# A change to a kernel

A Trainium2 kernel in raw Bass. Each change is traced through the code before it is run; then its result is given, and at the end why.

## The inputs

From the reference program:

~~~python
D_MODEL = 1024
BATCH = 1
SEQ = 2048
DEPTH = 1
DEC_BATCH = 8
DEC_SEQ = 4
PAST_LEN = 2048
PAGE_SIZE = 128
HEAD_DIM = 64
N_ATTN_HEADS = 8
ATTN_WIDTH = N_ATTN_HEADS * HEAD_DIM
CONV_WIDTH = D_MODEL - ATTN_WIDTH
CONV_KERNEL = 31
CONV_HIST = CONV_KERNEL - 1
IN_WIDTH = 3 * ATTN_WIDTH + 2 * CONV_WIDTH
DILATED_PATTERNS = ((128, 1), (512, 4), (2048, 16))
WINDOW_MAX = max(w for w, _ in DILATED_PATTERNS)
NUM_BUCKETS = 32
MAX_DISTANCE = WINDOW_MAX
D_FF = 4 * D_MODEL
N_MOD = 6
EPS = 1e-6
kernel_name = "hybrid_dilated_attn_conformer_conv_step"
_drawn_inputs = setup_inputs
def setup_inputs(seed: int = 0) -> dict:
    key = jax.random.key(seed)
    ks = jax.random.split(key, 24)
    f32 = jnp.float32
    winc = min(WINDOW_MAX, PAST_LEN)
    nrm = lambda k, shape, s: s * jax.random.normal(k, shape, f32)
    return {
        "x_prompt": nrm(ks[0], (BATCH, SEQ, D_MODEL), 1.0),
        "x_sample": nrm(ks[1], (DEC_BATCH, DEC_SEQ, D_MODEL), 1.0),
        "cache_k": nrm(ks[2], (DEPTH, DEC_BATCH, winc, N_ATTN_HEADS, HEAD_DIM), 1.0),
        "cache_v": nrm(ks[3], (DEPTH, DEC_BATCH, winc, N_ATTN_HEADS, HEAD_DIM), 1.0),
        "state_conv": nrm(ks[4], (DEPTH, DEC_BATCH, CONV_HIST, CONV_WIDTH), 0.5),
        "c_prompt": nrm(ks[5], (BATCH, D_MODEL), 1.0),
        "c_sample": nrm(ks[6], (DEC_BATCH, D_MODEL), 1.0),
        "rel_bias": nrm(ks[7], (NUM_BUCKETS, N_ATTN_HEADS), 0.5),
        "norm1_g": 1.0 + nrm(ks[8], (DEPTH, D_MODEL), 0.02),
        "norm2_g": 1.0 + nrm(ks[9], (DEPTH, D_MODEL), 0.02),
        "w_ada": nrm(ks[10], (DEPTH, D_MODEL, N_MOD * D_MODEL), 0.5 * D_MODEL ** -0.5),
        "b_ada": nrm(ks[11], (DEPTH, N_MOD * D_MODEL), 0.02),
        "w_in": nrm(ks[12], (DEPTH, D_MODEL, IN_WIDTH), D_MODEL ** -0.5),
        "q_norm_g": 1.0 + nrm(ks[13], (DEPTH, HEAD_DIM), 0.02),
        "k_norm_g": 1.0 + nrm(ks[14], (DEPTH, HEAD_DIM), 0.02),
        "conv_dw": nrm(ks[15], (DEPTH, CONV_KERNEL, CONV_WIDTH), CONV_KERNEL ** -0.5),
        "conv_dw_b": nrm(ks[16], (DEPTH, CONV_WIDTH), 0.02),
        "conv_ln_g": 1.0 + nrm(ks[17], (DEPTH, CONV_WIDTH), 0.02),
        "conv_ln_b": nrm(ks[18], (DEPTH, CONV_WIDTH), 0.02),
        "w_pw2": nrm(ks[19], (DEPTH, CONV_WIDTH, CONV_WIDTH), CONV_WIDTH ** -0.5),
        "w_o": nrm(ks[20], (DEPTH, D_MODEL, D_MODEL), D_MODEL ** -0.5),
        "w_ff1": nrm(ks[21], (DEPTH, D_MODEL, D_FF), D_MODEL ** -0.5),
        "w_ff2": nrm(ks[22], (DEPTH, D_FF, D_MODEL), D_FF ** -0.5),
    }
def setup_inputs(seed=0):
    import zlib
    import numpy as np
    out = dict(_drawn_inputs(seed))
    spreads = {}
    factors = {'rel_bias': 4.233,
     'norm1_g': 2.864,
     'norm2_g': 6.217,
     'q_norm_g': 30.769,
     'k_norm_g': 8.587,
     'conv_dw_b': 8.0,
     'conv_ln_g': 27.521,
     'conv_ln_b': 70.684}
    for name, (base, spread) in spreads.items():
        noise = np.random.default_rng([zlib.crc32(name.encode()), seed]).standard_normal(out[name].shape)
        drawn = base * np.exp(spread * noise) if base else spread * noise
        out[name] = jnp.asarray(drawn.astype(out[name].dtype))
    for name, factor in factors.items():
        out[name] = (out[name] * factor).astype(out[name].dtype)
    return out
~~~

## The kernel

This version passes the check below. Parts that the changes do not touch are left out, as marked.

~~~python
from contextlib import ExitStack
import numpy as np
import concourse.bass as bass
from concourse import mybir
F32 = mybir.dt.float32
F32R = mybir.dt.float32r
U32 = mybir.dt.uint32
I32 = mybir.dt.int32
ALU = mybir.AluOpType
ACT = mybir.ActivationFunctionType
AX = mybir.AxisListType
P = 128
# ... lines 13 to 16 left out
DB, DS = 8, 4
NS = DB * DS
WINC = 2048
H, DH = 8, 64
AW = H * DH
# ... lines 22 to 25 left out
IN_W = 3 * AW + 2 * CW
FF = 4 * D
NMOD = 6 * D
NB = 128
# ... lines 30 to 84 left out
def build(nc, I, O):
# ... lines 86 to 94 left out
    acc_d = dram("acc_d", (3, SEQ, AW))
    st_d = dram("st_d", (3, SEQ, 2 * H))
    os_d = dram("os_d", (NS, AW))
# ... lines 98 to 101 left out
    with whole:
# ... lines 103 to 112 left out
        ident = keep("ident", [P, P])
# ... lines 114 to 122 left out
        def copy_cache(eng, n):
            b = n // 2
            for name, out in ((("cache_k", "new_k_sample"), ("cache_v", "new_v_sample"))[n % 2],):
                src = I[name][0, b].rearrange("r h d -> (r h d)")[DS * AW:WINC * AW]
                dst = O[out][0, b].rearrange("r h d -> (r h d)")[0:(WINC - DS) * AW]
                eng.dma_start(dst.rearrange("(a n) -> a n", a=16), src.rearrange("(a n) -> a n", a=16)).then_inc(copied, 16)
        class Chain:
            def __init__(self, eng, s):
                self.eng, self.s, self.n, self.last = eng, s, 0, 0
            def __call__(self, ins):
                self.n += 1
                ins.then_inc(self.s, 1)
                self.eng.wait_ge(self.s, self.n)
# ... lines 136 to 139 left out
            def need(self, n):
                if n > 0:
                    self.eng.wait_ge(self.s, n)
# ... lines 143 to 150 left out
        with ExitStack() as st:
            def sb(name, shape, dt=F32):
                return st.enter_context(nc.sbuf_tensor(name, shape, dt))
# ... lines 154 to 197 left out
            with nc.Block() as block:
                @block.gpsimd
                def _(pool):
                    pool.memset(ident[:], 0.0).then_inc(id_zero, 1)
                    pool.wait_ge(id_zero, 1)
                    pool.affine_select(out=ident[:], in_=ident[:], compare_op=ALU.not_equal, fill=1.0, base=0,
# ... lines 204 to 206 left out
                def _(sp):
                    sp.dma_start(c_sb[8:9, :], I["c_prompt"]).then_inc(c_in, 16)
                    sp.dma_start(c_sb[0:8, :], I["c_sample"]).then_inc(c_in, 16)
                    w_view = I["w_ada"][0].rearrange("(k p) n -> p k n", p=P)
# ... lines 211 to 218 left out
                def _(act):
                    small = [(vecs[V_N1:V_N1 + 8, :], I["norm1_g"][0].rearrange("(k p) -> k p", p=P)),
                             (vecs[V_N2:V_N2 + 8, :], I["norm2_g"][0].rearrange("(k p) -> k p", p=P)),
                             (vecs[V_CB:V_CB + 4, :], I["conv_dw_b"][0].rearrange("(k p) -> k p", p=P)),
                             (vecs[V_LG:V_LG + 4, :], I["conv_ln_g"][0].rearrange("(k p) -> k p", p=P)),
                             (vecs[V_LB:V_LB + 4, :], I["conv_ln_b"][0].rearrange("(k p) -> k p", p=P)),
                             (taps[:], I["conv_dw"][0].rearrange("j (k p) -> (j k) p", p=P)),
                             (rel33[0:BUCKETS, :], I["rel_bias"]),
                             (hotP[:], I["hot_p"]), (hotS[:], I["hot_s"]), (outS[:], I["out_s"]),
                             (ownT[:], I["own_t"]), (selT[:], I["sel_t"])]
                    for t in range(2):
                        small.append((relS[64 * t:64 * t + 32, :], I["rel_bias"]))
                        small.append((relS[64 * t + 32:64 * t + 64, :], I["rel_bias"]))
                    small.append((b_rows[:], I["b_ada"].to_broadcast([9, NMOD])))
# ... lines 233 to 237 left out
                    for i in range(NT + 1):
# ... lines 239 to 241 left out
                        src = I["x_prompt"][0, i * P:(i + 1) * P, :] if i < NT else I["x_sample"].rearrange("b t d -> (b t) d")
# ... lines 243 to 263 left out
                def _(pe):
                    pe.wait_ge(id_done, 1)
                    pe.wait_ge(silu_done, 1)
                    for k in range(KT):
                        mm = pe.transpose(cT_ps[:, k * 9:(k + 1) * 9], silu_c[:, k * P:(k + 1) * P], ident[0:9, 0:9])
                    mm.then_inc(cT_pe, 1)
                    pe.wait_ge(small_in, 16 * (SMALL + 2))
                    pe.transpose(vec_ps[:, 0:V_ALL], vecs[:], ident[0:V_ALL, 0:V_ALL])
                    pe.transpose(vec_ps[:, 128:128 + TAPS * CC], taps[:], ident[0:TAPS * CC, 0:TAPS * CC]).then_inc(vec_pe, 1)
                    pe.wait_ge(cT_done, 1)
                    def tables(g):
# ... lines 275 to 277 left out
                        if g < 3 * H:
                            h, p = divmod(g, 3)
# ... lines 280 to 303 left out
                    for j in range(M_ALL):
                        c0 = M_SRC[j // 8] * D + (j % 8) * P
                        mm = pe.transpose(modT_ps[:, j * 9:(j + 1) * 9], mod[:, c0:c0 + P], ident[0:9, 0:9])
                    mm.then_inc(modT_pe, 1)
                @block.vector
                def _(v):
# ... lines 310 to 325 left out
                    def table_copy(g):
                        v.wait_ge(tb_pe, g + 1)
                        if g < 3 * H:
                            h, p = divmod(g, 3)
# ... lines 330 to 358 left out
        def projection(tag, col0, ncols, body):
            st = ExitStack()
            with st:
                def sb(name, shape, dt=F32):
                    return st.enter_context(nc.sbuf_tensor(tag + name, shape, dt))
                def ps(name, shape, dt=F32):
                    return st.enter_context(nc.psum_tensor(tag + name, shape, dt))
                def sm(name):
                    return sem(tag + name)
# ... lines 368 to 378 left out
                w_ld = [sm("w_ld0"), sm("w_ld1")]
                w_hid, w_lod = sm("w_hi_done"), sm("w_lo_done")
                x_ld = [sm("x_ld0"), sm("x_ld1")]
                x_nrmd, xt_pe, h_done, hi_done, lo_done = sm("x_nrm_done"), sm("xt_pe"), sm("h_done"), sm("hi_done"), sm("lo_done")
                z_pe, hv = sm("z_pe"), sm("hv")
                def load_w(sp):
                    for k in range(KT):
                        if k >= 2:
                            sp.wait_ge(w_lod, k - 1)
                        sp.dma_start(w_raw[:, k % 2], I["w_in"][0, k * P:(k + 1) * P, col0:col0 + ncols]).then_inc(w_ld[k % 2], 16)
                def load_x(sp, i):
                    if i >= 2:
                        sp.wait_ge(x_nrmd, i - 1)
                    src = I["x_prompt"][0, i * P:(i + 1) * P, :] if i < NT else I["x_sample"].rearrange("b t d -> (b t) d")
                    sp.dma_start(x_in[0:rows_of(i), i % 2], src).then_inc(x_ld[i % 2], 16)
                def split_w_hi(act):
                    for k in range(KT):
                        act.wait_ge(w_ld[k % 2], 16 * (k // 2 + 1))
                        act.activation(w_hi[:, k], w_raw[:, k % 2], ACT.Copy).then_inc(w_hid, 1)
# ... lines 398 to 401 left out
                def norm_x(act, i):
# ... lines 403 to 406 left out
                    act.activation(x_nrm[0:n], x_in[0:n, i % 2], ACT.Copy, scale=rstd1[0:n, i:i + 1]).then_inc(x_nrmd, 1)
                def turn_x(pe, i):
# ... lines 409 to 412 left out
                    for k in range(KT):
                        mm = pe.transpose(xt_ps[:, k, 0:n], x_nrm[0:n, k * P:(k + 1) * P], ident[0:n, 0:n])
# ... lines 415 to 423 left out
                def modulate_sample(v, step):
                    v.wait_ge(xt_pe, NT + 1)
                    v.wait_ge(lo_done, NT)
                    for k in range(KT):
                        view = h_full[:, k, 0:NS].rearrange("p (b t) -> p b t", t=DS)
                        step(v.tensor_tensor(view, xt_ps[:, k, 0:NS].rearrange("p (b t) -> p b t", t=DS),
                                             gain1[:, k, 0:DB].unsqueeze(2).to_broadcast([P, DB, DS]), ALU.mult))
                        ins = v.tensor_tensor(view, view, modT[:, M_SH1 + k, 0:DB].unsqueeze(2).to_broadcast([P, DB, DS]), ALU.add)
                    ins.then_inc(h_done, 1)
                def split_hi(act, i):
# ... lines 434 to 437 left out
                    act.activation(h_hi[:, i % 2, :, 0:n], h_full[:, :, 0:n], ACT.Copy).then_inc(hi_done, 1)
# ... lines 439 to 445 left out
                def products(pe, i, bank_free):
                    n = rows_of(i)
                    pe.wait_ge(lo_done, i + 1)
                    for c in range(NC):
# ... lines 450 to 453 left out
                        for k in range(KT):
# ... lines 455 to 457 left out
                            cols = slice(c * 512, (c + 1) * 512)
# ... lines 459 to 462 left out
                body(dict(sb=sb, ps=ps, sm=sm, z_ps=z_ps, z_pe=z_pe, hv=hv, load_w=load_w, load_x=load_x,
# ... lines 464 to 467 left out
        with conv:
            gluT = conv.enter_context(nc.sbuf_tensor("gluT", [P, CC, HIST + SEQ], F32))
            gluS = conv.enter_context(nc.sbuf_tensor("gluS", [P, CC, DB, HIST + DS], F32))
# ... lines 471 to 492 left out
            def values_and_gates(f):
                sm = f["sm"]
                v_sb = f["sb"]("v_sb", [P, 2, AW])
# ... lines 496 to 499 left out
                v_done, gate_done, glu_done = sm("v_done"), sm("gate_done"), sm("glu_done")
                g_pe, g_out, v_out = sm("g_pe"), sm("g_out"), [stored["v_out0"], stored["v_out1"]]
                dw_done, dw_out = sm("dw_done"), sm("dw_out")
                tail_out, hist_in, hist_pe, hist_cp = stored["tail_out"], sm("hist_in"), sm("hist_pe"), sm("hist_cp")
                z_ps, z_pe = f["z_ps"], f["z_pe"]
                with nc.Block() as block:
                    @block.sync
                    def _(sp):
                        f["load_x"](sp, 0)
                        f["load_x"](sp, 1)
                        sp.dma_start(hist[:], I["state_conv"][0].rearrange("(a b) t c -> (b t) a c", a=2)).then_inc(hist_in, 16)
                        f["load_w"](sp)
                        sp.dma_start(O["new_conv_sample"][0, :, 0:HIST - DS, :], I["state_conv"][0, :, DS:HIST, :]).then_inc(tail_out, 16)
                        for i in range(NT + 1):
# ... lines 514 to 519 left out
                            else:
                                for b in range(DB):
# ... lines 522 to 529 left out
                        for b in range(DB):
# ... lines 531 to 534 left out
                        sp.wait_ge(tail_out, 16 * (2 + DB))
                        sp.wait_ge(v_out[0], 16 * (8 + DB))
# ... lines 537 to 544 left out
                    def _(act):
# ... lines 546 to 550 left out
                        for i in range(NT + 1):
# ... lines 552 to 561 left out
                            act.activation(v_sb[0:n, i % 2], z_ps[(3 * i) % 4][0:n], ACT.Copy).then_inc(v_done, 1)
# ... lines 563 to 601 left out
                    def _(pe):
                        def turn_glu(i):
# ... lines 604 to 607 left out
                            for c in range(CC):
                                mm = pe.transpose(g_ps[:, c, 0:n], glu[0:n, i % 2, c * P:(c + 1) * P], ident[0:n, 0:n])
# ... lines 610 to 612 left out
                        for a in range(2):
                            if a == 1:
                                pe.wait_ge(hist_cp, 1)
                            for c in range(CC):
                                mm = pe.transpose(g_ps[:, c, 0:120], hist[:, a, c * P:(c + 1) * P], ident[0:120, 0:120])
# ... lines 618 to 626 left out
            projection("vu_", 2 * AW, AW + 2 * CW, values_and_gates)
            end_stage()
            def queries_and_keys(f):
                sm = f["sm"]
                raw = f["sb"]("raw", [P, 2, 2 * AW])
                sqr = f["sb"]("sqr", [P, 2 * AW])
                nrm = f["sb"]("nrm", [P, 2, 2 * AW])
# ... lines 634 to 640 left out
                gain_in, gain_set, raw_done, rs_done = sm("gain_in"), sm("gain_set"), sm("raw_done"), sm("rs_done")
                nrm_half, nrm_done, t_pe, t_done = sm("nrm_half"), sm("nrm_done"), sm("t_pe"), sm("t_done")
                k_out, t_out = [stored["k_out0"], stored["k_out1"]], [sm("t_out0"), sm("t_out1")]
                dw_done, dw_out = sm("dw_done"), sm("dw_out")
                z_ps, z_pe = f["z_ps"], f["z_pe"]
                with nc.Block() as block:
                    @block.sync
                    def _(sp):
                        f["load_x"](sp, 0)
                        f["load_x"](sp, 1)
                        sp.dma_start(gains[:, 0, :], I["q_norm_g"].to_broadcast([P, DH])).then_inc(gain_in, 16)
                        sp.dma_start(gains[:, 1, :], I["k_norm_g"].to_broadcast([P, DH])).then_inc(gain_in, 16)
# ... lines 653 to 662 left out
                        sp.wait_ge(k_out[0], 16 * (8 + DB))
# ... lines 664 to 667 left out
                    def _(pool):
                        heads = lambda ap: ap.rearrange("p (s h d) -> p s h d", s=2, d=DH)
                        def norm_qk(i):
# ... lines 671 to 684 left out
                            if i < NT:
                                pool.dma_start(O["new_k_prompt"][0, 0, i * P:(i + 1) * P].rearrange("t h d -> t (h d)"),
                                               nrm[:, i % 2, AW:]).then_inc(k_out[i % 2], 16)
                            else:
                                for b in range(DB):
                                    pool.dma_start(O["new_k_sample"][0, b, WINC - DS:WINC].rearrange("t h d -> t (h d)"),
                                                   nrm[DS * b:DS * b + DS, i % 2, AW:]).then_inc(k_out[i % 2], 16)
# ... lines 692 to 699 left out
                    def _(act):
                        def turned(i):
# ... lines 702 to 704 left out
                            for s in range(2):
                                act.wait_ge(t_pe, 2 * i + s + 1)
                                ins = act.activation(qkT[:, i % 2, s, :, 0:n], t_ps[:, s, :, 0:n], ACT.Copy)
# ... lines 708 to 716 left out
                        for i in range(NT + 1):
# ... lines 718 to 726 left out
                            for s in range(2):
                                act.wait_ge(z_pe, 2 * i + s + 1)
                                act.activation(raw[0:n, i % 2, s * AW:(s + 1) * AW], z_ps[(2 * i + s) % 4][0:n], ACT.Copy)
                                if i >= 1 and s == 0:
                                    act.wait_ge(rs_done, i)
                                ins = act.activation(sqr[0:n, s * AW:(s + 1) * AW], z_ps[(2 * i + s) % 4][0:n], ACT.Square)
# ... lines 733 to 770 left out
                    def _(pe):
                        def turn_qk(i):
# ... lines 773 to 776 left out
                            for s in range(2):
                                for c in range(4):
                                    mm = pe.transpose(t_ps[:, s, c, 0:n], nrm[0:n, i % 2, (4 * s + c) * P:(4 * s + c + 1) * P], ident[0:n, 0:n])
# ... lines 780 to 789 left out
            projection("qk_", 0, 2 * AW, queries_and_keys)
            end_stage()
        with ExitStack() as st:
            def sb(name, shape, dt=F32):
                return st.enter_context(nc.sbuf_tensor("pa_" + name, shape, dt))
            def ps(name, shape, dt=F32):
                return st.enter_context(nc.psum_tensor("pa_" + name, shape, dt))
            def sm(name):
                return sem("pa_" + name)
            PAIRS = H // 2
# ... lines 800 to 805 left out
            probT = sb("probT", [P, 3, 2, 2 * NB])
            o_sb = sb("o_sb", [P, 2, NT, P])
            stat = sb("stat", [P, 3, NT, 2, H])
            s_bank = [[ps(f"s_ps{hh}{i}", [P, 512]) for i in range(2)] for hh in range(2)]
            t_ps = [ps(f"t_ps{i}", [P, 2, 2 * NB]) for i in range(2)]
            o_ps = [ps(f"o_ps{i}", [P, 2, P]) for i in range(2)]
            bias_in, pair_in = sm("bias_in"), [sm("pair_in0"), sm("pair_in1")]
            s_pe, s_done, e_done, t_pe, tv_done, ta_done, o_pe, o_done = (
                sm(x) for x in ("s_pe", "s_done", "e_done", "t_pe", "tv_done", "ta_done", "o_pe", "o_done"))
            o_out, st_out = [sm("o_out0"), sm("o_out1")], sm("st_out")
            units = [(hp, p, t) for hp in range(PAIRS) for p in range(3) for t in range(NT)]
            N = len(units)
            def s_ps(u, hh):
# ... lines 819 to 821 left out
            def turned(eng, u):
                if by_act(u):
                    eng.wait_ge(ta_done, u // 4 + 1)
                else:
                    eng.wait_ge(tv_done, u + 1 - u // 4)
# ... lines 827 to 829 left out
            def tokens(p, t, prev):
                d, nb = blocks(p)
                r, n = divmod(t, nb)
                first, count = (n - prev) * NB * d + r, (1 + prev) * NB
                return slice(first, first + (count - 1) * d + 1, d)
# ... lines 835 to 847 left out
            with nc.Block() as block:
                @block.sync
                def _(sp):
                    def load_pair(hp):
# ... lines 852 to 856 left out
                        rows = O["new_v_prompt"][0, 0].rearrange("t h d -> t (h d)")[:, hp * P:(hp + 1) * P]
                        for p in range(3):
                            for src, dst in by_block(rows, p, vp[:, b, p]):
# ... lines 860 to 865 left out
                    for q in range(3 * PAIRS):
                        hp, p = divmod(q, 3)
# ... lines 868 to 886 left out
                def _(pe):
                    def scores(u):
                        hp, p, t = units[u]
                        b, prev = hp % 2, has_prev(p, t)
                        if u % (3 * NT) == 0:
                            pe.wait_ge(pair_in[b], 16 * 8 * (hp // 2 + 1))
                        for hh in range(2):
                            if u >= 2:
                                pe.wait_ge(s_done, 2 * (u - 2) + hh + 1)
                            part = slice(hh * DH, hh * DH + DH)
                            pe.matmul(s_ps(u, hh)[:, 0:(1 + prev) * NB], qT[part, b, tokens(p, t, 0)], kT[part, b, tokens(p, t, prev)],
                                      start=True, stop=True).then_inc(s_pe, 1)
                    def turn(u):
                        prev = has_prev(*units[u][1:3])
# ... lines 901 to 903 left out
                        for hh in range(2):
                            for j in range(1 + prev):
                                mm = pe.transpose(t_ps[u % 2][:, hh, j * NB:(j + 1) * NB], prob[:, u % 4, hh, j * NB:(j + 1) * NB], ident[:])
                        mm.then_inc(t_pe, 1)
                    def weigh(u):
                        hp, p, t = units[u]
# ... lines 910 to 913 left out
                        for hh in range(2):
                            for j in range(1 + prev):
                                mm = pe.matmul(o_ps[u % 2][:, hh], probT[:, u % 3, hh, j * NB:(j + 1) * NB],
                                               vp[:, hp % 2, p, t - prev + j, :], start=j == 0, stop=j == prev)
                        mm.then_inc(o_pe, 1)
                    for u in range(N + 5):
                        if u < N:
                            scores(u)
# ... lines 922 to 925 left out
                def copy_turned(eng, u, copy, done):
                    cols = slice(0, (1 + has_prev(*units[u][1:3])) * NB)
                    eng.wait_ge(t_pe, u + 1)
                    if u >= 3:
                        eng.wait_ge(o_pe, u - 2)
                    copy(probT[:, u % 3, :, cols], t_ps[u % 2][:, :, cols]).then_inc(done, 1)
                @block.vector
                def _(v):
                    v.wait_ge(bias_in, 16 * H)
                    for u in range(N + 5):
                        if u < N:
                            hp, p, t = units[u]
                            prev = has_prev(p, t)
                            cols = slice(0, (1 + prev) * NB)
                            for hh in range(2):
                                h = 2 * hp + hh
                                v.wait_ge(s_pe, 2 * u + hh + 1)
                                if u >= 4:
                                    v.wait_ge(e_done, 2 * (u - 4) + hh + 1)
                                v.tensor_tensor_reduce(score[:, u % 4, hh, cols], s_ps(u, hh)[:, cols], bias[:, h, p, (1 - prev) * NB:2 * NB],
# ... lines 946 to 948 left out
                        if u >= 5:
# ... lines 950 to 954 left out
                            own = o_ps[w % 2][:].rearrange("p a c -> p (a c)")
# ... lines 956 to 958 left out
                def _(act):
                    for u in range(N + 3):
                        if u < N:
                            hp, p, t = units[u]
                            cols = slice(0, (1 + has_prev(p, t)) * NB)
# ... lines 964 to 968 left out
                                act.activation(prob[:, u % 4, hh, cols], score[:, u % 4, hh, cols], ACT.Exp, bias=stat[:, p, t, 0, h:h + 1],
                                               scale=-1.0, accum_out=stat[:, p, t, 1, h:h + 1]).then_inc(e_done, 1)
                        if u >= 3 and by_act(u - 3):
                            copy_turned(act, u - 3, lambda out, src: act.activation(out, src, ACT.Copy), ta_done)
        end_stage()
        with ExitStack() as st:
            def sb(name, shape, dt=F32):
                return st.enter_context(nc.sbuf_tensor("sa_" + name, shape, dt))
            def ps(name, shape, dt=F32):
                return st.enter_context(nc.psum_tensor("sa_" + name, shape, dt))
            def sm(name):
                return sem("sa_" + name)
            G = 4
# ... lines 982 to 989 stand in the diff
            score = sb("score", [P, SKEYS])
            prob = sb("prob", [P, 3, SKEYS])
            mins = sb("mins", [P, 8])
            mask = sb("mask", [P, H])
            probT = sb("probT", [P, 8, P])
            probN = sb("probN", [DS, P])
            o_m = sb("o_m", [P, AW])
            o_r = sb("o_r", [P, 2, DH])
            k_ps = [ps(f"k_ps{i}", [P, 4, P]) for i in range(2)]
            s_ps = ps("s_ps", [P, 3, 512])
# ... lines 1000 to 1009 stand in the diff
                    return r[WINC - 512:WINC].rearrange("(p j) c -> p j c", j=4)
                return r.rearrange("(p j) c -> p j c", j=16)[:, 0:DS, :]
            with nc.Block() as block:
                @block.sync
                def _(sp):
                    sp.dma_start(qs[:], qt_d[:, :, SEQ:TOK]).then_inc(small_in, 16)
                    sp.dma_start(ks[:], kt_d[:, :, SEQ:TOK]).then_inc(small_in, 16)
                    sp.dma_start(mask[:], I["mask_h"]).then_inc(small_in, 16)
                    def load_k(n):
# ... lines 1019 to 1026 stand in the diff
                    for g in range(DB // G):
                        for b in range(G * g, G * g + G):
                            if b % G == 0 and g >= 1:
# ... lines 1030 to 1036 stand in the diff
                        sp.wait_ge(o_done, g + 1)
                        for j in range(G):
                            b = G * g + j
                            sp.dma_start(os_d[DS * b:DS * b + DS].rearrange("t (h d) -> h t d", d=DH),
                                         o_r[32 * j:32 * j + 32, g % 2]).then_inc(o_out, 16)
                    sp.wait_ge(o_out, 16 * DB)
                @block.gpsimd
                def _(pool):
                    pool.memset(qblk[:], 0.0).then_inc(blk_zero, 1)
                    pool.wait_ge(blk_zero, 1)
                    pool.wait_ge(small_in, 16 * 5)
                    for c in range(4):
                        for hh in range(2):
                            part = slice(hh * DH, hh * DH + DH)
                            col = DS * (2 * c + hh)
                            ins = pool.tensor_copy(qblk[part, :, c, col:col + DS], qs[part, c, :].rearrange("p (b t) -> p b t", t=DS))
                    ins.then_inc(blk_done, 1)
                @block.tensor
                def _(pe):
# ... lines 1056 to 1081 stand in the diff
                        for j in range(3):
                            u = 3 * g + j
                            if u >= 2:
                                pe.wait_ge(p_cp, u - 1)
                            if j < 2:
                                for m in range(4):
                                    mm = pe.transpose(p_ps[u % 2][:, m * P:(m + 1) * P], prob[:, 0, (4 * j + m) * P:(4 * j + m + 1) * P], ident[:])
                            else:
                                mm = pe.transpose(p_ps[u % 2][0:DS, 0:P], prob[:, 0, 8 * P:8 * P + DS], ident[:])
                            mm.then_inc(p_pe, 1)
                        pe.wait_ge(p_cp, 3 * g + 3)
# ... lines 1093 to 1112 stand in the diff
                    step = Chain(v, sv)
# ... lines 1114 to 1124 stand in the diff
                        step(v.tensor_copy(score[:, 8 * P:SKEYS], s_ps[:, 2, 0:DS]))
                        v.sem_inc(s_read, 1)
                        if g >= 1:
                            v.wait_ge(o_pe, g)
                        for p in range(3):
                            ins = v.tensor_tensor_reduce(prob[:, p], score[:], sbias[:, p], 1.0, -NEG, ALU.add, ALU.min, mins[:, p:p + 1])
                        step(ins)
                        step(v.tensor_reduce(mins[:, 3:4], mins[:, 0:3], AX.X, ALU.min))
                        v.sem_inc(s_min, 1)
                        v.wait_ge(s_exp, g + 1)
                        step(v.tensor_reduce(mins[:, 7:8], mins[:, 4:7], AX.X, ALU.add))
                        step(v.reciprocal(mins[:, 7:8], mins[:, 7:8]))
                        step(v.tensor_tensor(prob[:, 0], prob[:, 0], prob[:, 1], ALU.add))
                        step(v.tensor_tensor(prob[:, 0], prob[:, 0], prob[:, 2], ALU.add))
                        v.tensor_scalar(prob[:, 0], prob[:, 0], mins[:, 7:8], None, ALU.mult).then_inc(soft, 1)
                    def p_copy(g):
                        for j in range(3):
                            u = 3 * g + j
                            v.wait_ge(p_pe, u + 1)
                            if j == 0 and g >= 1:
                                v.wait_ge(o_pe, g)
                            if j < 2:
                                v.tensor_copy(probT[:, 4 * j:4 * j + 4].rearrange("p m k -> p (m k)"), p_ps[u % 2][:]).then_inc(p_cp, 1)
                            else:
                                v.tensor_copy(probN[:], p_ps[u % 2][0:DS, 0:P]).then_inc(p_cp, 1)
                    def gather(g):
                        v.wait_ge(o_pe, g + 1)
                        step(v.tensor_tensor(o_m[:].rearrange("p (h d) -> p h d", d=DH), o_ps[:].rearrange("p (h d) -> p h d", d=DH),
# ... lines 1153 to 1163 stand in the diff
                    p_copy(1)
# ... lines 1165 to 1175 stand in the diff
                return st.enter_context(nc.sbuf_tensor("mx_" + name, shape, dt))
            def ps(name, shape, dt=F32):
                return st.enter_context(nc.psum_tensor("mx_" + name, shape, dt))
            def sm(name):
                return sem("mx_" + name)
            wo_hi = sb("wo_hi", [P, KT, D], F32R)
            wo_lo = sb("wo_lo", [P, KT, D], F32R)
            wp_hi = sb("wp_hi", [P, CC, CW], F32R)
            wp_lo = sb("wp_lo", [P, CC, CW], F32R)
            w_raw = sb("w_raw", [P, 2, D])
            gate_p = sb("gate_p", [P, D])
            gate_s = sb("gate_s", [NS, D])
            stat = sb("stat", [P, NT, 3, 2, H])
# ... lines 1189 to 1191 left out
            acc = sb("acc", [P, 2, 3, AW])
            o_n = sb("o_n", [P, AW])
# ... lines 1194 to 1219 left out
            S = {x: sm(x) for x in sems}
            w_ld, acc_in, dw_in, x_in_s = ([sm(f"{x}{i}") for i in range(2)] for x in ("w_ld", "acc_in", "dw_in", "x_in"))
            x1_out, h2_out = ([sm(f"{x}{i}") for i in range(2)] for x in ("x1_out", "h2_out"))
            WN = KT + 2
            def w_piece(n):
                if n < KT:
                    return I["w_o"][0, n * P:(n + 1) * P, :], w_raw[:, n % 2], wo_hi[:, n], wo_lo[:, n]
                m = 2 * (n - KT)
                flat = lambda ap: ap.rearrange("p k c -> p (k c)")
                return (I["w_pw2"][0, m * P:(m + 2) * P, :].rearrange("(k p) c -> p k c", p=P), w_raw[:, n % 2].rearrange("p (k c) -> p k c", k=2),
# ... lines 1230 to 1232 left out
            with nc.Block() as block:
                @block.sync
                def _(sp):
# ... lines 1236 to 1240 left out
                    def load_rest(i):
                        n = rows_of(i)
                        t = slice(i * P, i * P + n)
# ... lines 1244 to 1251 left out
                        src = I["x_prompt"][0, t, :] if i < NT else I["x_sample"].rearrange("b t d -> (b t) d")
                        sp.dma_start(x_in[0:n, i % 2], src).then_inc(x_in_s[i % 2], 16)
                    load_conv(0)
                    for n in range(WN):
# ... lines 1256 to 1265 left out
                        if n == 2:
                            load_rest(1)
                            sp.dma_start(gate_p[:], mod_d[8:9, 2 * D:3 * D].to_broadcast([P, D])).then_inc(S["gate_in"], 16)
                            sp.dma_start(gate_s[:], bass.AP(mod_d.tensor, 2 * D, [[NMOD, DB], [0, DS], [1, D]])).then_inc(S["gate_in"], 16)
# ... lines 1270 to 1315 left out
                def _(act):
                    def swish(i):
# ... lines 1318 to 1329 left out
                        act.activation(y_hi[:, :, 0:n], y_a[:, :, 0:n], ACT.Copy).then_inc(S["yhi_d"], 1)
                    def split_mix(i, part):
                        n = rows_of(i)
                        if part == 0:
# ... lines 1334 to 1336 left out
                            act.activation(m_hi[:, i % 2, 0:4, 0:n], a_ps[:, :, 0:n], ACT.Copy).then_inc(S["mhi_d"], 1)
                        else:
                            act.wait_ge(S["c_pe"], i + 1)
                            act.activation(m_hi[:, i % 2, 4:8, 0:n], c_ps[:, :, 0:n], ACT.Copy).then_inc(S["mhi_d"], 1)
# ... lines 1341 to 1356 left out
                    for n in range(WN):
# ... lines 1358 to 1363 left out
                        act.activation(w_piece(m)[2], like(m, w_raw[:, n % 2]), ACT.Copy).then_inc(S["w_hid"], 1)
# ... lines 1365 to 1376 left out
                def _(v):
# ... lines 1378 to 1472 left out
                    for k in range(KT):
                        view = h2[:, NT % 2, k, 0:NS].rearrange("p (b t) -> p b t", t=DS)
                        step(v.tensor_tensor(view, h_ps[:, k, 0:NS].rearrange("p (b t) -> p b t", t=DS),
                                             gain2[:, k, 0:DB].unsqueeze(2).to_broadcast([P, DB, DS]), ALU.mult))
                        ins = v.tensor_tensor(view, view, modT[:, M_SH2 + k, 0:DB].unsqueeze(2).to_broadcast([P, DB, DS]), ALU.add)
                    ins.then_inc(S["h2_d_"], 1)
                @block.tensor
                def _(pe):
                    def turn_dw(i):
# ... lines 1482 to 1485 left out
                        for c in range(CC):
                            mm = pe.transpose(dw_ps[0:n, c * P:(c + 1) * P], dwt[:, i % 2, c, 0:n], ident[:])
                        mm.then_inc(S["dw_pe"], 1)
                    def turn_y(i):
# ... lines 1490 to 1493 left out
                        for c in range(CC):
                            mm = pe.transpose(y_ps[:, c, 0:n], y_n[0:n, c * P:(c + 1) * P], ident[0:n, 0:n])
                        mm.then_inc(S["y_pe"], 1)
                    def turn_o(i):
# ... lines 1498 to 1501 left out
                        for c in range(4):
                            mm = pe.transpose(a_ps[:, c, 0:n], o_n[0:n, c * P:(c + 1) * P], ident[0:n, 0:n])
                        mm.then_inc(S["a_pe"], 1)
                    def pointwise(i):
# ... lines 1506 to 1511 left out
                        for c in range(CC):
                            out, cols = c_ps[:, c, 0:n], slice(c * P, (c + 1) * P)
# ... lines 1514 to 1518 left out
                    def project(i, c):
# ... lines 1520 to 1522 left out
                        for k in range(KT):
# ... lines 1524 to 1529 left out
                            hi, lo, cols = m_hi[:, i % 2, k, 0:n], m_lo[:, i % 2, k, 0:n], slice(c * 512, (c + 1) * 512)
# ... lines 1531 to 1534 left out
                    def turn_x(i):
# ... lines 1536 to 1539 left out
                        for k in range(KT):
                            mm = pe.transpose(h_ps[:, k, 0:n], x1n[0:n, k * P:(k + 1) * P], ident[0:n, 0:n])
# ... lines 1542 to 1561 left out
        with ExitStack() as st:
            def sb(name, shape, dt=F32):
                return st.enter_context(nc.sbuf_tensor("ff_" + name, shape, dt))
# ... lines 1565 to 1584 left out
            def sm(name):
                return sem("ff_" + name)
            hhi_d, hlo_d, w_hid, w_lod, u_pe = sm("hhi_d"), sm("hlo_d"), sm("w_hid"), sm("w_lod"), sm("u_pe")
            relu_d, sqr_d, ahi_d, alo_d, y_d, ygate_d = sm("relu_d"), sm("sqr_d"), sm("ahi_d"), sm("alo_d"), sm("y_d"), sm("ygate_d")
            t_pe, out_d, fv = sm("t_pe"), sm("out_d"), sm("fv")
            w_ld, h_in = ([sm(f"{x}{i}") for i in range(2)] for x in ("w_ld", "h_in"))
            x1_in = [sm(f"x1_in{i}") for i in range(XR)]
# ... lines 1592 to 1602 left out
            def groups_before(n):
                run, r = divmod(n, PER_RUN)
                if run == len(RUNS):
                    return up_count(1, NBLK) + down_count(1, NBLK)
                blk, m = divmod(r, WT)
# ... lines 1608 to 1610 left out
            for n in range(2 * PER_RUN):
                run, r = divmod(n, PER_RUN)
# ... lines 1613 to 1619 left out
            def bank_free(eng, g):
                eng.wait_ge(alo_d if group_kind[g] == "up" else y_d, kind_count[g])
            with nc.Block() as block:
                @block.sync
                def _(sp):
# ... lines 1625 to 1630 left out
                    def load_w(n):
                        blk, m = divmod(n % PER_RUN, WT)
                        if n >= 2:
                            sp.wait_ge(w_lod, n - 1)
                        if m < FB:
                            f = blk * FB + m
                            src = I["w_ff1"][0, :, f * P:(f + 1) * P].rearrange("(k p) c -> p k c", p=P)
                            sp.dma_start(w_raw[:, n % 2].rearrange("p (k c) -> p k c", k=KT), src).then_inc(w_ld[n % 2], 16)
                        else:
                            src = I["w_ff2"][0, blk * FB * P:(blk + 1) * FB * P, (m - FB) * 2 * P:(m - FB + 1) * 2 * P].rearrange("(f p) c -> p f c", p=P)
# ... lines 1641 to 1675 left out
                def _(pool):
# ... lines 1677 to 1682 left out
                    for n in range(2 * PER_RUN):
                        run, r = divmod(n, PER_RUN)
                        blk, m = divmod(r, WT)
# ... lines 1686 to 1698 left out
                def _(act):
                    def split_w(n):
# ... lines 1701 to 1703 left out
                        act.activation(w_hi[:, n % 2], w_raw[:, n % 2], ACT.Copy).then_inc(w_hid, 1)
                    def split_h(run, k):
# ... lines 1706 to 1709 left out
                        act.activation(h_hi[:, k, 0:T], h_raw[:, k % 2, 0:T], ACT.Copy).then_inc(hhi_d, 1)
                    def gate(run, k):
                        act.wait_ge(y_d, down_count(run, NBLK - 1) + (k + 1) * RUNS[run][2])
                        act.activation(y[:, k, 0:SEQ // 2], y[:, k, 0:SEQ // 2], ACT.Copy, scale=modT[:, M_G2 + k, 8:9]).then_inc(ygate_d, 1)
# ... lines 1714 to 1716 left out
                    for n in range(2 * PER_RUN):
                        run, r = divmod(n, PER_RUN)
                        blk, m = divmod(r, WT)
# ... lines 1720 to 1747 left out
                def _(v):
# ... lines 1749 to 1761 left out
                    for run, (_, width, nch) in enumerate(RUNS):
                        for blk in range(NBLK):
# ... lines 1764 to 1770 left out
                            for e in range(KT * nch):
                                k, c = divmod(e, nch)
# ... lines 1773 to 1783 left out
                    for k in range(KT):
                        view = y[:, k, SEQ // 2:MAXT].rearrange("p (b t) -> p b t", t=DS)
                        ins = v.tensor_tensor(view, view, modT[:, M_G2 + k, 0:DB].unsqueeze(2).to_broadcast([P, DB, DS]), ALU.mult)
# ... lines 1787 to 1789 left out
                def _(pe):
                    def finish(run):
                        first = len(tiles[0]) * run
                        pe.wait_ge(ygate_d, KT * (run + 1))
                        for j in range(first, first + len(tiles[run])):
# ... lines 1795 to 1800 left out
                            for k in range(KT):
                                mm = pe.transpose(out_ps[0:n, k * P:(k + 1) * P], y[:, k, o:o + n], ident[:])
                            mm.then_inc(t_pe, 1)
                    for n in range(2 * PER_RUN):
                        run, r = divmod(n, PER_RUN)
                        blk, m = divmod(r, WT)
# ... lines 1807 to 1814 left out
                        for half in range(1 if up else 2):
                            for c in range(nch):
# ... lines 1817 to 1820 left out
                                tok = slice(c * width, (c + 1) * width)
                                last = KT if up else FB
                                for k in range(last):
                                    if up:
                                        if r == 0 and c == 0:
                                            pe.wait_ge(hlo_d, run * KT + k + 1)
                                        w = slice(k * P, (k + 1) * P)
                                        hi, lo = h_hi[:, k, tok], h_lo[:, k, tok]
                                    else:
                                        w = slice(k * 2 * P + half * P, k * 2 * P + (half + 1) * P)
# ... lines 1831 to 1836 left out
        with nc.Block() as block:
            @block.sync
            def _(sp):
                sp.wait_ge(copied, 16 * 2 * DB)
_INS = ["x_prompt", "x_sample", "cache_k", "cache_v", "state_conv", "c_prompt", "c_sample", "rel_bias", "norm1_g",
        "norm2_g", "w_ada", "b_ada", "w_in", "q_norm_g", "k_norm_g", "conv_dw", "conv_dw_b", "conv_ln_g", "conv_ln_b",
        "w_pw2", "w_o", "w_ff1", "w_ff2"]
_OUTS = [("y_prompt", (1, SEQ, D)), ("y_sample", (DB, DS, D)), ("new_k_prompt", (1, 1, WINC, H, DH)),
         ("new_v_prompt", (1, 1, WINC, H, DH)), ("new_conv_prompt", (1, 1, HIST, CW)),
         ("new_k_sample", (1, DB, WINC, H, DH)), ("new_v_sample", (1, DB, WINC, H, DH)),
         ("new_conv_sample", (1, DB, HIST, CW))]
# ... lines 1848 to 1863 left out
~~~

## The check

Each version is built for the chip and then run in the instruction-level simulator with its race detector on. The run must end, and the outputs must be finite and agree with the reference within bounds. A version can fail by a data race, a semaphore race, a deadlock, NaN or inf, wrong values, a read of memory that it has not written, or a refusal by the build. The simulator fills memory that was never written with NaN and refuses most reads of bytes that still belong to an earlier tile.

## Change 1, to the kernel above

~~~diff
--- before.py
+++ after.py
@@ -982,8 +982,9 @@
             qs = sb("qs", [P, 4, NS])
             ks = sb("ks", [P, 4, NS])
             qblk = sb("qblk", [P, DB, 4, NS])
-            kn = sb("kn", [P, 2, 2, 4, AW])
-            kTt = sb("kTt", [P, 2, 4, 4, P])
+            KB = 5
+            kn = sb("kn", [P, 4, 4, AW])
+            kTt = sb("kTt", [P, KB, 4, 4, P])
             vn = sb("vn", [P, G, 2, 4, AW])
             vnew = sb("vnew", [DS, DB, AW])
             sbias = sb("sbias", [P, 3, SKEYS])
@@ -1000,10 +1001,14 @@
             p_ps = [ps(f"p_ps{i}", [P, 512]) for i in range(2)]
             o_ps = ps("o_ps", [P, 512])
             small_in, blk_zero, blk_done = sm("small_in"), sm("blk_zero"), sm("blk_done")
-            k_in, v_in = [sm("k_in0"), sm("k_in1")], sm("v_in")
+            k_in, v_in = [sm(f"k_in{i}") for i in range(4)], sm("v_in")
+            k_cpa = sm("k_cpa")
             k_pe, k_cp, s_pe, soft, p_pe, p_cp, o_pe, o_done, o_out, sv = (sm(x) for x in ("k_pe", "k_cp", "s_pe", "soft", "p_pe", "p_cp", "o_pe", "o_done", "o_out", "sv"))
             s_read, s_min, s_exp = sm("s_read"), sm("s_min"), sm("s_exp")
-            units = [(b, a) for b in range(DB) for a in range(2)]
+            units = [(G * g + j, a) for g in range(DB // G) for a in range(2) for j in range(G)]
+            def copied_to(eng, g):
+                eng.wait_ge(k_cp, (g + 2) // 2)
+                eng.wait_ge(k_cpa, (g + 1) // 2)
             def rows(cache, b, a):
                 r = cache[0, b].rearrange("r h d -> r (h d)")
                 if a == 0:
@@ -1019,8 +1024,8 @@
                         b, a = units[n]
                         if n >= 4:
                             sp.wait_ge(k_pe, 4 * (n - 3))
-                        sp.dma_start(kn[:, (n // 2) % 2, a], rows(I["cache_k"], b, a)).then_inc(k_in[(n // 2) % 2], 16)
-                    for n in range(4):
+                        sp.dma_start(kn[:, n % 4], rows(I["cache_k"], b, a)).then_inc(k_in[n % 4], 16)
+                    for n in range(5):
                         load_k(n)
                     sp.dma_start(vnew[:], O["new_v_sample"][0, :, WINC - DS:WINC].rearrange("b t h d -> t b (h d)")).then_inc(small_in, 16)
                     sp.dma_start(sbias[:].rearrange("p a c -> p (a c)"), sbias_d).then_inc(small_in, 16)
@@ -1030,7 +1035,7 @@
                                 sp.wait_ge(o_pe, g)
                             for a in range(2):
                                 sp.dma_start(vn[:, b % G, a], rows(I["cache_v"], b, a)).then_inc(v_in, 16)
-                            for n in (2 * b + 4, 2 * b + 5):
+                            for n in (2 * b + 5, 2 * b + 6):
                                 if n < 2 * DB:
                                     load_k(n)
                     for g in range(DB // G):
@@ -1056,26 +1061,29 @@
                     def turn(n, c):
                         b, a = units[n]
                         if c == 0:
-                            pe.wait_ge(k_in[(n // 2) % 2], 16 * (2 * (n // 4) + 2))
+                            pe.wait_ge(k_in[n % 4], 16 * (n // 4 + 1))
                         g = 4 * n + c
                         if g >= 2:
-                            pe.wait_ge(k_cp, g - 1)
+                            copied_to(pe, g - 2)
                         for j in range(4):
-                            mm = pe.transpose(k_ps[g % 2][:, j, :], kn[:, (n // 2) % 2, a, j, c * P:(c + 1) * P], ident[:])
+                            mm = pe.transpose(k_ps[g % 2][:, j, :], kn[:, n % 4, j, c * P:(c + 1) * P], ident[:])
                         mm.then_inc(k_pe, 1)
-                    def scores(n):
-                        b, a = units[n]
-                        part = slice(32 * (b % G), 32 * (b % G) + 32)
-                        pe.wait_ge(k_cp, 4 * n + 4)
-                        if n == 0:
+                    def scores(q):
+                        g, a = divmod(q, 2)
+                        copied_to(pe, 4 * (G * q + G - 1) + 3)
+                        if q == 0:
                             pe.wait_ge(blk_done, 1)
-                        if b % G == 0 and a == 0 and b >= G:
-                            pe.wait_ge(s_read, b // G)
+                        if a == 0 and g >= 1:
+                            pe.wait_ge(s_read, g)
                         for c in range(4):
-                            mm = pe.matmul(s_ps[part, a, :], qblk[:, b, c, :], kTt[:, n % 2, c].rearrange("p j k -> p (j k)"), start=c == 0, stop=c == 3)
+                            for j in range(G):
+                                mm = pe.matmul(s_ps[32 * j:32 * j + 32, a, :], qblk[:, G * g + j, c, :],
+                                               kTt[:, (G * q + j) % KB, c].rearrange("p j k -> p (j k)"), start=c == 0, stop=c == 3)
                         if a == 1:
                             for c in range(4):
-                                mm = pe.matmul(s_ps[part, 2, 0:DS], qblk[:, b, c, :], ks[:, c, DS * b:DS * b + DS], start=c == 0, stop=c == 3)
+                                for j in range(G):
+                                    b = G * g + j
+                                    mm = pe.matmul(s_ps[32 * j:32 * j + 32, 2, 0:DS], qblk[:, b, c, :], ks[:, c, DS * b:DS * b + DS], start=c == 0, stop=c == 3)
                         mm.then_inc(s_pe, 1)
                     def values(g):
                         pe.wait_ge(soft, g + 1)
@@ -1093,20 +1101,22 @@
                         pe.wait_ge(v_in, 16 * 2 * G * (g + 1))
                         if g >= 1:
                             pe.wait_ge(o_done, g)
+                        for m in range(8):
+                            for j in range(G):
+                                part = slice(32 * j, 32 * j + 32)
+                                pe.matmul(o_ps[part, :], probT[:, m, part], vn[:, j, m // 4, m % 4, :], start=m == 0, stop=False)
                         for j in range(G):
                             part = slice(32 * j, 32 * j + 32)
-                            for m in range(8):
-                                pe.matmul(o_ps[part, :], probT[:, m, part], vn[:, j, m // 4, m % 4, :], start=m == 0, stop=False)
                             mm = pe.matmul(o_ps[part, :], probN[:, part], vnew[:, G * g + j, :], start=False, stop=True)
                         mm.then_inc(o_pe, 1)
                     for n in range(2 * DB):
                         for c in range(4):
                             turn(n, c)
-                        if n >= 1:
-                            scores(n - 1)
-                        if n == 2 * G + 2:
+                        if n % G == 0 and n >= G:
+                            scores(n // G - 1)
+                        if n == 3 * G:
                             values(0)
-                    scores(2 * DB - 1)
+                    scores(2 * DB // G - 1)
                     values(1)
                 @block.vector
                 def _(v):
@@ -1114,11 +1124,11 @@
                     def k_copy(g):
                         n, c = divmod(g, 4)
                         v.wait_ge(k_pe, g + 1)
-                        if n >= 2:
-                            v.wait_ge(s_pe, n - 1)
-                        v.tensor_copy(kTt[:, n % 2, c], k_ps[g % 2][:]).then_inc(k_cp, 1)
+                        if n >= KB:
+                            v.wait_ge(s_pe, (n - KB) // G + 1)
+                        v.tensor_copy(kTt[:, n % KB, c], k_ps[g % 2][:]).then_inc(k_cp, 1)
                     def soften(g):
-                        v.wait_ge(s_pe, 2 * G * (g + 1))
+                        v.wait_ge(s_pe, 2 * (g + 1))
                         if g == 0:
                             v.wait_ge(small_in, 16 * 5)
                         v.tensor_copy(score[:, 0:8 * P], s_ps[:, 0:2, :].rearrange("p a k -> p (a k)"))
@@ -1153,11 +1163,11 @@
                                              mask[:].unsqueeze(2).to_broadcast([P, H, DH]), ALU.mult))
                         v.tensor_reduce(o_r[:, g % 2], o_m[:].rearrange("p (h d) -> p d h", d=DH), AX.X, ALU.add).then_inc(o_done, 1)
                     for n in range(2 * DB):
-                        for c in range(4):
+                        for c in (0, 2):
                             k_copy(4 * n + c)
                         if n == 2 * G:
                             soften(0)
-                        if n == 2 * G + 2:
+                        if n == 3 * G:
                             p_copy(0)
                             gather(0)
                     soften(1)
@@ -1165,11 +1175,23 @@
                     gather(1)
                 @block.scalar
                 def _(act):
-                    for g in range(DB // G):
+                    def k_copy(g):
+                        n, c = divmod(g, 4)
+                        act.wait_ge(k_pe, g + 1)
+                        if n >= KB:
+                            act.wait_ge(s_pe, (n - KB) // G + 1)
+                        act.activation(kTt[:, n % KB, c], k_ps[g % 2][:], ACT.Copy).then_inc(k_cpa, 1)
+                    def exps(g):
                         act.wait_ge(s_min, g + 1)
                         for p in range(3):
                             ins = act.activation(prob[:, p], prob[:, p], ACT.Exp, bias=mins[:, 3:4], scale=-1.0, accum_out=mins[:, 4 + p:5 + p])
                         ins.then_inc(s_exp, 1)
+                    for n in range(2 * DB):
+                        for c in (1, 3):
+                            k_copy(4 * n + c)
+                        if n == 2 * G + 1:
+                            exps(0)
+                    exps(1)
         end_stage()
         with ExitStack() as st:
             def sb(name, shape, dt=F32):
~~~

### Trace

1. The diff, in order.
- Buffers: `kn` becomes `[P, 4, 4, AW]`, and `kTt` grows from 2 to `KB = 5` slots.
- Semaphores: `k_in` becomes four, `k_cpa` is new, and `copied_to` waits on `k_cp` and `k_cpa`.
- `units` is reordered to g, a, j.
- Loads: slot `n % 4`, five loads up front, later ones `2 * b + 5` and `2 * b + 6`.
- PE `turn`: new slot and new waits.
- PE `scores(q)`: now covers four units, one `s_pe` increment each.
- PE `values`: loops swapped. PE main loop: `scores` every G units, `values(0)` at n = 12.
- Vector: copies only c = 0, 2. Its `s_pe` counts change, and `p_copy(0)`/`gather(0)` move to n = 12.
- Scalar: copies c = 1, 3, with `exps(0)` after n = 9.

2. Space. `kn` stays at 32768 bytes and `kTt` becomes 5*2048*4 = 40960. In bytes per partition: qs 512, ks 512, qblk 4096, kn 32768, kTt 40960, vn 65536, vnew 16384, sbias 12336 (SKEYS = 1028), score 4112, prob 12336, mins and mask 64, probT 4096, probN 512, o_m 2048, o_r 512. The sum is 196784. The Trainium skill (SBUF) gives about 208 KiB usable, which leaves about 16,000 for the kept tensors. Their full list is left out; `ident` takes 512 of it. No overflow is shown. PSUM is 2 + 3 + 2 + 1 = 8 banks, unchanged.

3. Loads. Does unit n overwrite a slot still being read? `sp.wait_ge(k_pe, 4 * (n - 3))` means units 0..n-4 are turned, and unit n-4 is the last user of slot n % 4. For n = 4 the wait is 4, for n = 15 it is 48. The arrival wait `16 * (n // 4 + 1)` gives 16 for units 0..3, 32 for 4..7 and 64 for 12..15. Only one load per semaphore is in flight, because load n follows a turn that already waited for load n-4. Closed.

4. Load order. Units 0..4 come first, then b = 0 issues 5, 6; b = 1: 7, 8; b = 2: 9, 10; b = 3: 11, 12; b = 4: 13, 14; b = 5: 15. Before b = 4, SP waits `o_pe` for 1. `values(0)` runs after turn(12), whose data was issued at b = 3, so there is no circle there. `vnew` and `sbias` are issued after load 4, which waits `k_pe >= 4`. Turning unit 0 needs neither `small_in` nor `blk_done`, so that is free too.

5. `copied_to`. The even groups up to g number g//2 + 1 = (g + 2)//2, and the odd ones (g + 1)//2. Group parity equals c parity, so Vector drains bank `k_ps[0]` and Scalar drains `k_ps[1]`. PE refills bank g % 2 only after group g-2 is copied. At g = 2 the `k_cpa` wait is for 0, which is met at once. No bank is shared in time.

6. `kTt` slots. Unit n reuses the slot of unit n-5, which belongs to q = (n-5)//4, and both copiers wait `s_pe >= (n - KB) // G + 1`. Unit 5 waits 1, unit 9 waits 2, unit 13 waits 3. scores(0) follows turn(4), scores(1) follows turn(8) and scores(2) follows turn(12). Unit 8 takes slot 3 (unit 3, free at `s_pe` 1), while scores(1) reads slots 4, 0, 1, 2. No overwrite and no circle here.

7. Interleaved groups. In `scores`, the c loop is outside and j inside, so four accumulation groups are open in one bank. Each is M = 32 at partitions 32j, so each has its own quadrant. The Trainium skill (PSUM) says `first_mm` clears bank × written quadrants and that groups in different quadrants of one bank are independent. The same holds for `o_ps` in `values`: `start=m == 0` per quadrant, and probN closes each. The `s_pe` increment sits on the last matmul, and the skill says matmuls complete in program order. Values are sound.

8. New engine order around the softmax: can Vector, Scalar and PE circle? Vector at n = 8 runs `k_copy(32)` and `k_copy(34)`, then `soften(0)`. It has then made 18 `k_cp` increments (groups 0, 2, ..., 34). `soften(0)` waits `s_pe >= 2`. PE reaches scores(1) after turn(8), whose groups 32..35 need copies only up to group 33. scores(1) needs `copied_to(31)`. So `s_pe` becomes 2, and Vector reads the scores, takes the minima and raises `s_min` to 1. Then it stops at `v.wait_ge(s_exp, g + 1)`, that is, 1.

9. The only increment of `s_exp` is in `exps`. On Scalar the loop is `for c in (1, 3): k_copy(4 * n + c)` and then `if n == 2 * G + 1: exps(0)`. With G = 4 that is n = 9, so Scalar must first finish groups 37 and 39. Group 39 begins with `act.wait_ge(k_pe, 40)`.

10. PE for unit 9:
- Group 36: `copied_to(34)` waits `k_cp >= 18`, met, and `k_cpa >= 17`, met.
- Group 37: `copied_to(35)` waits `k_cp >= 18` and `k_cpa >= 18`, both met. Scalar's copy of group 35 has no tie to Vector's softmax.
- Group 38: `copied_to(36)` waits `k_cp >= 19`. The 19th increment is Vector's copy of group 36, at Vector's n = 9, after `soften(0)`.

`k_pe` therefore stands at 38. Scalar copies group 37 (`k_pe >= 38`) and then waits for 40.

11. Could that be loosened by any other path? Vector copies group 36 only after `soften(0)` returns, and `soften(0)` waits `s_exp >= 1`. `s_exp` needs Scalar past group 39. Group 39 needs PE past group 38, which needs `k_cp` 19 from Vector. `k_cp` has no other source, since Scalar increments `k_cpa`. Each queue runs its own instructions in order, so no schedule avoids it. The circle is closed: Vector on `s_exp`, Scalar on `k_pe`, PE on `k_cp`.

12. Remaining places. scores(2) waits `s_read >= 1`, which `soften(0)` raises before its exp wait. `p_copy(0)` at Vector n = 12 meets `values(0)` at PE n = 12, after turn(12). At the end, `exps(1)` follows all Scalar copies and `soften(1)` follows all Vector copies, so the second softmax would not circle. New operands: the Scalar copy reads fp32 PSUM and writes fp32 SBUF, which is legal.

13. Weighing. Slots, counts, quadrants and banks hold up to the first softmax, and no race precedes it. The fault is the place of `exps(0)`, after Scalar's unit 9 copies, while Vector halts before its own unit 9 copies with only two `k_ps` banks. It is met on every schedule. The forecast is a hang with `k_pe` at 38, `k_cp` at 18 and `s_exp` at 0.

Verdict before the run: it deadlocks (chance of passing: 2 in 100).

### Result

The version deadlocked.

~~~text
DeadlockException: Deadlock detected!
simulate(): machine quiescent with 10 timeline(s) still parked — deadlock:
  Core 0: DVE waits for ACT, ACT waits for PE, PE waits for DVE.
  Core 0: DVE is stuck at I-13590 (TensorReduce, kernel.py:1145): sa_s_exp (Sem131) is 0 and must be >= 1. ACT I-13740 (Activation, kernel.py:1187) would add 1, but comes 4 instructions after I-13735, where ACT is stuck; 1 more instruction would add to it.
  Core 0: ACT is stuck at I-13735 (EventSemaphore, just before kernel.py:1183): sa_k_pe (Sem119) is 38 and must be >= 40. PE I-13219 (Matmult, kernel.py:1069) would add 1, but comes 4 instructions after I-13215, where PE is stuck; 25 more instructions would add to it.
  Core 0: PE is stuck at I-13215 (EventSemaphore, just before kernel.py:1069): sa_k_cp (Sem120) is 18 and must be >= 19. DVE I-13601 (TensorCopy, kernel.py:1129) would add 1, but comes 6 instructions after I-13590, where DVE is stuck; 13 more instructions would add to it.
  Core 0: PL is stuck at I-13795 (EventSemaphore, just before kernel.py:108): barrier_Pool_Activation_PE_DVE_SP_gather (Sem96) is 0 and must be >= 4. ACT I-13786 (Drain, just after kernel.py:1187) 
~~~

## Trying a fix

Steps 9 to 11 found it: `sa_s_exp` 0 at DVE, `sa_k_pe` 38 of 40 at ACT and `sa_k_cp` 18 of 19 at PE. The repair must start `exps(0)` before Scalar's unit 9 copies, matching Vector's `soften(0)` at `n == 2 * G`.

~~~diff
--- before.py
+++ after.py
@@ -1190,5 +1190,5 @@
                         for c in (1, 3):
                             k_copy(4 * n + c)
-                        if n == 2 * G + 1:
+                        if n == 2 * G:
                             exps(0)
                     exps(1)
~~~

Before `exps(0)` Scalar now needs only group 35 and `k_pe` 36. PE gets there with copies through group 33, then runs scores(1), so `s_min` and `s_exp` rise and Vector reaches group 36. Scalar's copies from group 37 on wait behind the softmax, yet neither `soften(0)` nor scores(1) needs them. `values(0)` and the `s_pe` counts for units 9 and 13 also line up. Space is unchanged; a hidden race after the first softmax is the remaining risk. Chance of passing: 93 in 100.

The patched version passed the check.

The pass confirms that the deadlock is gone and that nothing it hid fails the check; the patched version was not run on a chip. The patch cures the fault. It gives up Scalar's group 37 copy ahead of `exps(0)`. "must start `exps(0)` before Scalar's unit 9 copies" is too strict: ahead of group 39 suffices. "needs only group 35 and `k_pe` 36" omits `s_pe` >= 1. No other printed place needs mending.

## Why change 1 failed

The rule comes from the code: each engine meets its waits in program order, so waits that form a cycle hang whatever the timing. Before the change Scalar made no copies here, so its exponentials waited on `s_min` alone. A chip would hang too, since the Trainium skill's page on debugging hangs names unsatisfiable semaphore waits as a cause; this was not run on one.

The trace in hindsight. The forecast before the change was run was right, and steps 9 to 11 decided it. The counts agree on a recount: 18 even groups up to 34, and a `k_cp` wait of (36 + 2) // 2 = 19. The byte sum of 196784 also recounts. Step 2 left the kept tensors open because their lines are left out; the build reached simulation, so space sufficed. Steps 3 to 7 and 12, on load slots, `kTt` reuse, interleaved quadrant groups and the second softmax, agree with the pass of the patched version, as far as a simulator shows.

To carry over. When a loop's work is split over two engines that also exchange a handshake inside that loop, compare the iteration at which each engine reaches the handshake. Then check that the work queued before the later one needs nothing, directly or through a third engine, that the waiting engine still has to issue.
